# A change to a kernel

A Trainium2 kernel in raw Bass for eight cores. Each change is traced through the code before it is run; then its result is given, and at the end why.

## The inputs

From the reference program:

~~~python
D_MODEL = 2048
BATCH = 4
SEQ = 2048
DEPTH = 2
POOL_WIDTH = D_MODEL // 2
POOL_GROUPS = 4
POOL_GROUP_DIM = POOL_WIDTH // POOL_GROUPS
POOL_WINDOWS = (2, 4, 8, 16)
RWKV_WIDTH = D_MODEL // 2
RWKV_HEAD_DIM = 64
RWKV_HEADS = RWKV_WIDTH // RWKV_HEAD_DIM
DECAY_LORA = 64
AAA_LORA = 64
MV_LORA = 32
RMS_EPS = 1e-6
LNX_EPS = 64e-5
N_SHIFT_COLS = 4 * RWKV_WIDTH + DECAY_LORA + AAA_LORA
N_IN = 2 * POOL_WIDTH + N_SHIFT_COLS + 2 * D_MODEL
def setup_inputs(seed: int = 0) -> dict:
    key = jax.random.key(seed)
    ks = jax.random.split(key, 32)
    f32 = jnp.float32
    nrm = lambda k, shape, s: jax.random.normal(k, shape, f32) * s
    L, Lm = DEPTH, DEPTH - 1
    H, N = RWKV_HEADS, RWKV_HEAD_DIM
    return {
        "x": nrm(ks[0], (BATCH, SEQ, D_MODEL), 1.0),
        "c": nrm(ks[1], (BATCH, D_MODEL), 1.0),
        "w_ada": nrm(ks[2], (L, D_MODEL, 3 * D_MODEL), D_MODEL ** -0.5),
        "b_ada": nrm(ks[3], (L, 3 * D_MODEL), 0.02),
        "g_pre": 1.0 + nrm(ks[4], (L, D_MODEL), 0.05),
        "w_in": nrm(ks[5], (L, D_MODEL, N_IN), D_MODEL ** -0.5),
        "w_pool": nrm(ks[6], (L, POOL_GROUPS, POOL_GROUP_DIM, POOL_GROUP_DIM), POOL_GROUP_DIM ** -0.5),
        "pool_scale": jax.random.uniform(ks[7], (L, POOL_WIDTH), f32, 0.5, 1.5),
        "mu_shift": jax.random.uniform(ks[8], (L, N_SHIFT_COLS), f32, 0.0, 1.0),
        "w_decay_up": nrm(ks[9], (L, DECAY_LORA, RWKV_WIDTH), DECAY_LORA ** -0.5),
        "w0": jax.random.uniform(ks[10], (L, RWKV_WIDTH), f32, -3.0, 1.0),
        "w_aaa_up": nrm(ks[11], (L, AAA_LORA, RWKV_WIDTH), AAA_LORA ** -0.5),
        "a0": nrm(ks[12], (L, RWKV_WIDTH), 0.5),
        "w_mv_down": nrm(ks[13], (Lm, D_MODEL, MV_LORA), D_MODEL ** -0.5),
        "mu_mv": jax.random.uniform(ks[14], (Lm, MV_LORA), f32, 0.0, 1.0),
        "w_mv_up": nrm(ks[15], (Lm, MV_LORA, RWKV_WIDTH), MV_LORA ** -0.5),
        "mv0": nrm(ks[16], (Lm, RWKV_WIDTH), 0.5),
        "k_k": 0.85 + nrm(ks[17], (L, RWKV_WIDTH), 0.05),
        "k_a": 1.0 + nrm(ks[18], (L, RWKV_WIDTH), 0.05),
        "r_k": nrm(ks[19], (L, H, N), 0.1),
        "lnx_g": 1.0 + nrm(ks[20], (L, RWKV_WIDTH), 0.05),
        "lnx_b": nrm(ks[21], (L, RWKV_WIDTH), 0.02),
        "w_br_a": nrm(ks[22], (L, POOL_WIDTH, D_MODEL), POOL_WIDTH ** -0.5),
        "w_br_b": nrm(ks[23], (L, RWKV_WIDTH, D_MODEL), RWKV_WIDTH ** -0.5),
        "w_out": nrm(ks[24], (L, D_MODEL, D_MODEL), D_MODEL ** -0.5),
        "g_post": 1.0 + nrm(ks[25], (L, D_MODEL), 0.05),
    }
~~~

## The kernel

This version passes the check below. Parts that the changes do not touch are left out, as marked.

~~~python
import numpy as np
import concourse.bass as bass
import concourse.mybir as mybir
from concourse.bass_utils import run_bass_kernel_spmd
F32 = mybir.dt.float32
BF16 = mybir.dt.bfloat16
I32 = mybir.dt.int32
AF = mybir.ActivationFunctionType
ALU = mybir.AluOpType
AX = mybir.AxisListType
D = 2048
NT = 2048
# ... lines 13 to 17 left out
LNX_EPS = 64e-5
W = 512
NPR = 8
NSI = 4 * NPR
U0, ZA0, R0, K0, V0, Z0, LO0, GA0 = 0, 1024, 2048, 3072, 4096, 5120, 6144, 6272
CG_PRE, CPSC, CMU, CMU_LO, CMU_MV = 0, 16, 24, 56, 57
CW0, CA0, CMV0, CKK, CKA, CRK, CLG, CLB = 58, 66, 74, 82, 90, 98, 106, 114
# ... lines 25 to 27 left out
DHW, DHA, DHMV, DKA2, DOKA, DHKK, DNKK, DHPS = 34, 42, 50, 58, 66, 74, 82, 90
# ... lines 29 to 31 left out
HSZ = 32768
NPT = 20
# ... lines 34 to 46 left out
    def up(self, name, *label, by=1):
        n = self.total.get(name, 0) + by
        self.total[name] = n
        assert (name,) + label not in self.now, (name, label)
        self.now[(name,) + label] = n
        return self.handle(name), by
    def dma(self, name, *label):
        return self.up(name, *label, by=16)
    def at(self, name, *label):
        if self.counts is None:
            return self.handle(name), 1
        return self.handle(name), self.counts[(name,) + label]
    def so_far(self, name):
        return self.handle(name), self.total[name]
class Ring:
# ... lines 62 to 73 left out
    def ap(self, *label):
        return self.aps[self.where[label] % len(self.aps)]
    def free(self, *label):
        return self.sig.handle("%s%d" % (self.name, self.where[label] % len(self.aps))), 1
# ... lines 78 to 80 left out
class Eng:
# ... lines 82 to 85 left out
    def wait_ge(self, sem, val):
        if val <= 0 or self.had.get(sem.name, 0) >= val:
            return
        self.had[sem.name] = val
        if self.held is not None:
            self.e.wait_ge(*self.held)
            self.held = None
        if ATTACH:
            self.held = (sem, val)
        else:
            self.e.wait_ge(sem, val)
# ... lines 97 to 105 left out
    def mm(self, out, lhsT, rhs, start=True, stop=True):
        return self._on(self.e.matmul(out, lhsT, rhs, start=start, stop=stop))
    def tr(self, out, in_, ident):
        return self._on(self.e.transpose(out, in_, ident))
    def act(self, out, in_, func, bias=None, scale=1.0, accum=None):
        kw = {}
        if bias is not None:
            kw["bias"] = bias
        if accum is not None:
            kw["accum_out"] = accum
        return self._on(self.e.activation(out=out, in_=in_, func=func, scale=scale, **kw))
    def copy(self, out, in_, scale=1.0):
        return self.act(out, in_, AF.Copy, scale=scale)
    def tt(self, out, a, b, op):
        return self._on(self.e.tensor_tensor(out=out, in0=a, in1=b, op=op))
    def ts1(self, out, a, s, op):
        return self._on(self.e.tensor_single_scalar(out=out, in_=a, scalar=s, op=op))
    def ts2(self, out, a, s1, s2, op0, op1):
        return self._on(self.e.tensor_scalar(out=out, in0=a, scalar1=s1, scalar2=s2, op0=op0, op1=op1))
    def stt(self, out, a, s, b, op0, op1):
        return self._on(self.e.scalar_tensor_tensor(out=out, in0=a, scalar=s, in1=b, op0=op0, op1=op1))
    def cp(self, out, in_):
        return self._on(self.e.tensor_copy(out=out, in_=in_))
# ... lines 129 to 167 left out
def is_full(l, tb):
    return l == 0 or tb >= 2
# ... lines 170 to 172 left out
def pseq(l, si, ni):
    p, tb = divmod(si, 4)
    return 4 * si + ni if l == 0 else 12 * p + (0, 2, 4, 8)[tb] + ni
# ... lines 176 to 194 left out
        for tb in (range(4) if l == 0 else (2, 3)):
# ... lines 196 to 202 left out
    p, tb = divmod(si, 4)
# ... lines 204 to 253 left out
def emit(nc, counts):
    S = Signals(nc, counts)
    up, dm, at = S.up, S.dma, S.at
# ... lines 257 to 287 left out
    ident = sb("ident", [128, 128], BF16)
# ... lines 289 to 293 left out
    bd1 = sb("bd1", [128, 128], BF16)
    bdm = sb("bdm", [128, 128], BF16)
    sel1 = sb("sel1", [128, 2], BF16)
    selm = sb("selm", [128, 2], BF16)
    selb = sb("selb", [128, 4, 128], BF16)
# ... lines 299 to 312 left out
    FA, FB = pF[:, 0:512], pF[:, 512:1024]
    FC = nc.alloc_psum_tensor("pFC", [128, 512], F32).ap()
    BU = nc.alloc_psum_tensor("pBU", [128, 512], F32).ap()
    BY = nc.alloc_psum_tensor("pBY", [128, 512], F32).ap()
    FCb = FC.bitcast(BF16)
    FCu = FC.rearrange("p (u x) -> p u x", x=64)
# ... lines 319 to 325 stand in the diff
    def un(h, c):
        return h * 4 + c // 2
    def halfs(c):
        return slice((c % 2) * 64, (c % 2) * 64 + 64)
    def hds(h):
        return slice(h * 64, h * 64 + 64)
    def v3(x):
        return x.rearrange("p (c t) -> p c t", t=64)
    def col(l, c):
        return cols[l][:, c:c + 1]
    def dc(l, c):
        return dcs[l][:, c:c + 1]
# ... lines 338 to 345 left out
    class Ph0:
        A.reset(0)
        hT = big[:, 0:HSZ].rearrange("p (a b) -> p a b", b=NT)
# ... lines 349 to 371 left out
        e.act(thc, cT, AF.Tanh, scale=0.5).then_inc(*up("act_setup", "thc"))
# ... lines 373 to 420 left out
    def newton_dve(e, ev, lab, v, ti, nb):
# ... lines 422 to 424 left out
        def own(step):
            e.wait_ge(*at(ev, "newton", step, *lab))
# ... lines 427 to 511 left out
        for tb in range(4):
            mod(e, 0, Ph0.hT, tb, "act")
    def gsc_dve(e, l):
        e.stt(gsc, modc[l][:, 16:32], 1.0, cols[l][:, CG_PRE:CG_PRE + 16], ALU.add, ALU.mult).then_inc(*up("dve_setup", "gsc", l))
    def ph0_dve(e):
# ... lines 517 to 522 left out
        e.tt(modc[0][:, 0:32], BU[:, 0:32], cols[0][:, CB_ADA:CB_ADA + 32], ALU.add).then_inc(*up("dve_setup", "modc0"))
        e.wait_ge(*at("dve_setup", "modc0"))
        gsc_dve(e, 0)
        e.wait_ge(*at("dve_setup", "gsc", 0))
        for tb in range(4):
            mod(e, 0, Ph0.hT, tb, "dve")
    class Main:
        def __init__(m, l, hT, off):
# ... lines 531 to 537 stand in the diff
            A.reset(off)
            T = A.take
            m.pw = [T([128, 16, 128], BF16) for _ in range(4)]
            m.pl0 = 0 if l == 0 else HF
            m.plb = [T([128, NT - m.pl0], BF16) for _ in range(2)]
# ... lines 543 to 558 left out
            m.z2 = [T([128, W], F32) for _ in range(m.nb)]
            m.wl = [T([128, 8], F32) for _ in range(4)]
            m.Wt = T([128, 8, 65], F32)
            m.ktt, m.vtk = ([T([128, 4, 128], BF16) for _ in range(2)] for _ in range(2))
            m.BR = [T([128, 8, 128], BF16).rearrange("p u (a t) -> p u a t", a=2) for _ in range(2)]
            m.AX, m.AP = (T([128, 8, 128], BF16).rearrange("p u (a t) -> p u a t", a=2) for _ in range(2))
            m.mRK = [T([128, 8, 64], BF16) for _ in range(2)]
            m.Mt = T([128, 8, 128], BF16)
# ... lines 567 to 573 stand in the diff
            m.f_y = T([128, W], F32)
            m.yb, m.bxB = (T([128, W], BF16) for _ in range(2))
            m.yo = [T([128, W], BF16) for _ in range(2)]
            m.vt = T([128, 3, 8], F32)
            m.n2 = T([128, 8], F32)
            m.hlE, m.hlB, m.hTE, m.hTB = (T([128, 128], BF16) for _ in range(4))
# ... lines 580 to 596 left out
    def tsl(tb):
        return slice(tb * W, (tb + 1) * W)
# ... lines 599 to 629 left out
        for tb in range(4):
# ... lines 631 to 654 left out
        for tb in range(4):
# ... lines 656 to 683 left out
        for tb in range(4):
# ... lines 685 to 701 left out
        kind, i, a, b, tb = g[:5]
# ... lines 703 to 733 left out
    def dense_pool(e, m, g):
        l = m.l
        kind, i, a, b, tb, _, last = g
# ... lines 737 to 745 left out
    def evict_act(e, m, g):
        l = m.l
        lab = kind, i, a, b, tb = g[:5]
        H = m.ring.ap(*lab)
# ... lines 750 to 781 left out
    def evict_dve(e, m, g):
        l = m.l
        lab = kind, i, a, b, tb = g[:5]
        H = m.ring.ap(*lab)
# ... lines 786 to 824 left out
        p, tb = divmod(k, 4)
# ... lines 826 to 838 left out
    def pool_dve(e, m, lab):
        l = m.l
        kind, i, a, b, tb = lab
# ... lines 842 to 844 left out
        cur, n, sh, lo = m.ub, 0, 1, 1
        e.wait_ge(*m.last_pool(lab))
        while sh < wwin:
            nb = bufs[n % 2]
# ... lines 849 to 866 left out
    def store_sp(e, m, g):
# ... lines 868 to 873 left out
        elif kind == "w":
# ... lines 875 to 877 left out
            e.dma(yabT[dt * 128:(dt + 1) * 128, tsl(tb)], m.st[n % 2]).then_inc(*dm("s_st%d" % (n % 2), l, n))
    def add_labels(m):
# ... lines 880 to 888 left out
        def last_zq(n):
            g = sts[n - 1]
            return m.ring.emptied(*g) if g[0] == "w" else (S.handle("dve_D"), 0)
        def last_ub(lab):
            n = [u[1:] for u in us].index(lab[1:])
            return at("dve_D", l, *us[n - 1]) if n else (S.handle("dve_D"), 0)
# ... lines 895 to 921 stand in the diff
        p, tb = divmod(k, 4)
        full = is_full(l, tb)
        ps_ = slice(p * 128, (p + 1) * 128)
        ar = m.ar[k % 2]
        def u(*s):
            return up("pe_E", l, *s, k)
        if j == 1:
# ... lines 929 to 966 stand in the diff
            e.wait_ge(*at("act_E", l, "vb", k))
            e.wait_ge(*at("dve_E", l, "kt", k))
            Hb = H.bitcast(BF16)
            for b in range(4):
                e.tr(Hb[:, b * 128:(b + 1) * 128], m.kt[:, b * 128:(b + 1) * 128], ident)
                i = e.tr(Hb[:, 512 + b * 128:512 + (b + 1) * 128], m.vb[:, b * 128:(b + 1) * 128], ident)
            i.then_inc(*u("T1"))
        elif j == 17:
            H, was = m.ring.take("T2", k)
            e.wait_ge(*was)
            e.wait_ge(*at("dve_E", l, "bt", k))
            Hb = H.bitcast(BF16)
# ... lines 979 to 982 left out
    def e_act(e, m, k, j):
        l = m.l
        p, tb = divmod(k, 4)
        full = is_full(l, tb)
        q = k % 2
        def u(*s):
            return up("act_E", l, *s, k)
        def y_done():
            if k >= 2:
                e.wait_ge(*at("pe_B", l, "S", 7, k - 2))
                if is_full(l, (k - 2) % 4):
                    e.wait_ge(*at("pe_B", l, "y", k - 2))
        if j == 0:
            e.wait_ge(*at("dve_P", l, pseq(l, k, 0)))
            if k >= 1:
                e.wait_ge(*at("pe_E", l, "ss", k - 1))
            e.act(m.bxE[0], m.f[0], AF.Square, scale=col(l, CKK + p)).then_inc(*u("kk2"))
        elif j == 1:
            e.wait_ge(*at("pe_E", l, "w", k))
            if k >= 1 and is_full(l, (k - 1) % 4):
# ... lines 1003 to 1014 stand in the diff
                e.wait_ge(*at("dve_L", l, "one"))
            e.act(m.Wt[:, :, 1:65], v3(m.S_), AF.Exp, scale=-C0).then_inc(*u("W"))
            if k >= 3:
                e.wait_ge(*at("dve_B", l, "G", 7, k - 3))
            e.act(m.wl[k % 4], v3(m.S_)[:, :, 63], AF.Exp, scale=-C0).then_inc(*u("wl"))
            e.wait_ge(*at("act_E", l, "wl", k))
# ... lines 1021 to 1027 stand in the diff
                e.wait_ge(*at("pe_E", l, "T1", k - 1))
            e.copy(m.vb, m.fv[k % 2]).then_inc(*u("vb"))
            if full:
                e.wait_ge(*at("dve_P", l, pseq(l, k, 3)))
                e.wait_ge(*at("dve_E", l, "S", k))
                e.act(m.sg, m.f[3], AF.Tanh, scale=0.5).then_inc(*u("tz"))
        elif j == 15:
            Hb = m.ring.ap("T1", k).bitcast(BF16)
            e.wait_ge(*at("pe_E", l, "T1", k))
            y_done()
            e.copy(m.ktt[q].rearrange("p b x -> p (b x)"), Hb[:, 0:512])
            e.copy(m.vtk[q].rearrange("p b x -> p (b x)"), Hb[:, 512:1024]).then_inc(*m.ring.free("T1", k))
        elif j == 17:
            Hb = m.ring.ap("T2", k).bitcast(BF16)
            e.wait_ge(*at("pe_E", l, "T2", k))
# ... lines 1043 to 1048 left out
    def e_dve(e, m, k, j):
        l = m.l
        p, tb = divmod(k, 4)
        full = is_full(l, tb)
        ar = m.ar[k % 2]
        at_, rt = v3(ar[:, 0, :]), v3(ar[:, 1, :])
        def u(*s):
            return up("dve_E", l, *s, k)
        def own(*s):
            e.wait_ge(*at("dve_E", l, *s, k))
        if j == 2:
            e.wait_ge(*at("act_E", l, "low", k))
            e.ts2(m.sg, m.sg, 0.5, 0.5, ALU.mult, ALU.add).then_inc(*u("sig"))
        elif j == 3:
            own("sig")
            if k >= 1:
                e.wait_ge(*at("dve_E", l, "bt", k - 1))
            e.scan(m.S_, smask, m.sg).then_inc(*u("S"))
        elif j == 4:
            e.wait_ge(*at("act_E", l, "loa", k))
            if k >= 1:
                e.wait_ge(*at("dve_E", l, "rk" if is_full(l, (k - 1) % 4) else "kt", k - 1))
# ... lines 1071 to 1093 stand in the diff
            if k >= 1:
                e.wait_ge(*at("pe_E", l, "tr", k - 1))
# ... lines 1096 to 1128 stand in the diff
                e.wait_ge(*at("pe_F", l, 1, k - 1))
# ... lines 1130 to 1148 stand in the diff
        ps_ = slice(p * 128, (p + 1) * 128)
        if j == 0 and l == 0:
            e.wait_ge(*at("dve_P", l, pseq(l, k, 1)))
            e.dma(vfT[ps_, tsl(tb)], m.fv[k % 2]).then_inc(*dm("s_vf%d" % (k % 2), k))
        elif j == 0 and l == 1:
            if k >= 1:
                e.wait_ge(*at("dve_E", l, "v", k - 1))
            e.dma(m.vfb, vfT[ps_, tsl(tb)]).then_inc(*dm("l_vf", k))
    def f_pe(e, m, k, n):
        l = m.l
        full = is_full(l, k % 4)
# ... lines 1160 to 1162 left out
        def u():
            return up("pe_F", l, n, k)
# ... lines 1165 to 1174 left out
        elif n == 1:
# ... lines 1176 to 1178 left out
            for (h, c) in u2:
                u_, hv = un(h, c), halfs(c)
                i = e.mm(FCu[hv, u_, :], m.NP[0][hv, u_, 0, :], idx64[hv, :])
            i.then_inc(*u())
        elif n <= 7:
# ... lines 1184 to 1194 left out
            if s < 5:
                for (h, c) in u2:
                    u_, hv = un(h, c), halfs(c)
                    e.mm(FCu[hv, u_, :], NPa[hv, u_, 0, :], M[hv, u_, :])
            for (h, c) in u2:
                u_, hv = un(h, c), halfs(c)
# ... lines 1201 to 1207 left out
            if s == 0:
                for (h, c) in u2:
                    u_, hv = un(h, c), halfs(c)
                    i = e.mm(Fu[hv, u_, 64:128], m.mAK[hv, u_, :], m.vtk[q][hv, c // 2, h * 64:(h + 1) * 64])
            i.then_inc(*u())
        elif n == 8:
            e.wait_ge(*at("dve_F", l, "mP", k))
            e.wait_ge(*m.ring.emptied("T2", k))
            for (h, c) in u2:
                u_, hv = un(h, c), halfs(c)
                i = e.mm(Fu[hv, u_, :], m.mP[hv, u_, :], m.AX[hv, u_, :, :])
            i.then_inc(*u())
        else:
            e.wait_ge(*at("act_F", l, "AP", k))
            for (h, c) in u2:
                u_, hv = un(h, c), halfs(c)
# ... lines 1224 to 1228 left out
        def u(*s):
            return up("act_F", l, *s, k)
# ... lines 1231 to 1253 left out
    def f_dve(e, m, k, n):
        l = m.l
        full = is_full(l, k % 4)
# ... lines 1257 to 1259 left out
        def u(*s):
            return up("dve_F", l, *s, k)
# ... lines 1262 to 1285 left out
        elif n == 7:
            e.wait_ge(*at("dve_F", l, "P", 4, k))
            if k >= 1:
                e.wait_ge(*at("pe_F", l, 8, k - 1))
            e.tt(m.mP, Fu[:, :, 64:128], m.NP[1][:, :, 1, :], ALU.add).then_inc(*u("mP"))
        elif n == 9 and full:
            e.wait_ge(*at("act_F", l, "Mt", k))
            e.wait_ge(*at("dve_E", l, "rt", k))
            if k >= 1 and is_full(l, (k - 1) % 4):
                e.wait_ge(*at("pe_B", l, "y", k - 1))
            e.tt(m.R2.rearrange("p (cc par) x -> p par cc x", par=2), Fm[:, :, :, 64:128],
                 m.ar[q][:, 1, :].rearrange("p (cc par x) -> p par cc x", par=2, x=64), ALU.add).then_inc(*u("R2"))
    def b_pe(e, m, k, j):
        l = m.l
        tb = k % 4
        full = is_full(l, tb)
        q = k % 2
        if j < 16 and j % 2 == 0:
# ... lines 1304 to 1316 stand in the diff
            for h in range(2):
# ... lines 1318 to 1328 stand in the diff
        full = is_full(l, tb)
        if j < 16 and j % 2 == 0:
            c = j // 2
# ... lines 1332 to 1357 stand in the diff
            for b in range(4):
                i = e.mm(H[:, b * 128:(b + 1) * 128], selb[:, b, :], m.hTB)
            i.then_inc(*up("pe_B", l, "bc", k))
    def b_act(e, m, k, j):
        l = m.l
        tb = k % 4
        full = is_full(l, tb)
        if j < 16 and j % 2 == 1:
            c = j // 2
            e.wait_ge(*at("dve_B", l, "G", c, k))
# ... lines 1368 to 1374 stand in the diff
            e.copy(m.yb, BY).then_inc(*up("act_B", l, "yb", k))
            if k >= 1 and is_full(l, (k - 1) % 4):
                e.wait_ge(*at("dve_B", l, "yo", k - 1))
            e.copy(m.f_y, BY).then_inc(*up("act_B", l, "fy", k))
        elif full and j == 16:
            e.wait_ge(*at("dve_B", l, "yc", k))
            if k >= 1 and is_full(l, (k - 1) % 4):
                e.wait_ge(*at("pe_B", l, "var", k - 1))
            e.act(m.bxB, m.f_y, AF.Square).then_inc(*up("act_B", l, "sq", k))
    def b_dve(e, m, k, j):
        l = m.l
        p, tb = divmod(k, 4)
        full = is_full(l, tb)
        def u(*s):
            return up("dve_B", l, *s, k)
        def own(*s):
            e.wait_ge(*at("dve_B", l, *s, k))
        if j < 16 and j % 2 == 0:
# ... lines 1393 to 1395 left out
            if c == 0 and tb == 0:
                if k >= 1:
                    e.wait_ge(*at("dve_B", l, "G", 7, k - 1))
                if k >= 1:
                    e.wait_ge(*at("act_B", l, "H", 6, k - 1))
                    e.wait_ge(*at("dve_B", l, "Hb", 6, k - 1))
                e.cp(m.G, BU[:, 0:64]).then_inc(*u("G", c))
            else:
                if c > 0:
                    wprev = wl[:, c - 1:c]
                    e.wait_ge(*at("act_B", l, "H", c - 1, k))
                else:
                    wprev = m.wcm if tb == 2 else m.wl[(k - 1) % 4][:, 7:8]
                    e.wait_ge(*at("act_B", l, "H", 7, k - 1))
                kb, cb = (k, c - 1) if c > 0 else (k - 1, 7)
                if hb_made(l, kb % 4, cb):
                    e.wait_ge(*at("dve_B", l, "Hb", cb, kb))
                e.stt(m.G, m.G, wprev, BU[:, 0:64], ALU.mult, ALU.add).then_inc(*u("G", c))
            if c == 6 and tb == 1:
# ... lines 1415 to 1427 stand in the diff
                e.wait_ge(*at("pe_B", l, "tr", k - 1))
# ... lines 1429 to 1443 stand in the diff
        def u(*s):
# ... lines 1445 to 1451 stand in the diff
            own("o2")
            y_ = k % 2
            if k >= 2 and is_full(l, (k - 2) % 4):
                e.wait_ge(*at("s_yo%d" % y_, l, k - 2))
            elif k >= 4 and l == 1:
                e.wait_ge(*at("s_yo%d" % y_, l, k - 4))
            e.stt(m.yo[y_], m.f_y, 0.5, m.z2[k % m.nb], ALU.mult, ALU.mult).then_inc(*u("yo"))
    def hb_made(l, tb, c):
        return is_full(l, tb) if c < 7 else tb < 3 and is_full(l, tb + 1)
    def b2_dve(e, m, k, j):
        l = m.l
        tb = k % 4
        if j < 16 and j % 2 == 1:
            c = j // 2
            if hb_made(l, tb, c):
# ... lines 1467 to 1475 stand in the diff
        y = m.vt[:, 1, :]
        l = m.l
        def d(step):
            return up("dve_B", l, ("newton", step), k)
        def own(step):
            e.wait_ge(*at("dve_B", l, ("newton", step), k))
        e.ts1(ti, v.bitcast(I32), 1, ALU.logical_shift_right).then_inc(*d("s"))
        own("s")
        e.ts2(ti, ti, -1.0, MAGIC, ALU.mult, ALU.add).then_inc(*d("y0"))
        own("y0")
        for i in range(3):
            e.tt(nb, v, y, ALU.mult).then_inc(*d(("a", i)))
            own(("a", i))
            e.stt(nb, nb, -0.5, y, ALU.mult, ALU.mult).then_inc(*d(("b", i)))
            own(("b", i))
            e.stt(y, nb, 1.5, y, ALU.add, ALU.mult).then_inc(*d(("c", i)))
            own(("c", i))
# ... lines 1493 to 1499 stand in the diff
        before = m.slots[k - 1][1][NPT] if j == 0 and k > 0 else []
        return before + m.slots[k][1][j]
    def main_pe(e, m):
        prelude_pe(e, m)
        for k in range(NSI + 2):
            for j in range(NPT):
                if k >= 2:
                    b_pe(e, m, k - 2, j)
                if 1 <= k <= NSI and j % 2 == 0:
                    f_pe(e, m, k - 1, j // 2)
                if k >= 2:
# ... lines 1511 to 1518 stand in the diff
            for j in range(NPT):
                if k >= 2:
                    b_act(e, m, k - 2, j)
                if 1 <= k <= NSI and j % 2 == 0:
                    f_act(e, m, k - 1, j // 2)
                if k < NSI and j % 2 == 1:
# ... lines 1525 to 1531 left out
    def main_dve(e, m):
        prelude_dve(e, m)
        for k in range(NSI + 2):
            for j in range(NPT):
# ... lines 1536 to 1538 left out
                if k >= 3:
                    b3_dve(e, m, k - 3, j)
                if 1 <= k <= NSI and j % 2 == 0:
                    f_dve(e, m, k - 1, j // 2)
                if k < NSI and j % 2 == 1:
                    e_dve(e, m, k, j)
                for g in ready(m, k, j):
                    if g[0] not in ("Pc", "c"):
# ... lines 1547 to 1553 stand in the diff
    def main_pool(e, m, mg):
        prelude_pool(e, m)
        for k in range(NSI + 2):
            for j in range(NPT + 1):
                for g in m.slots[k][1][j]:
                    dense_pool(e, m, g)
            if k == NSI - 2:
                for ni in range(4):
                    e.wait_ge(*at("pe_D", m.l, "P", NSI - 1, NPR - 1, ni, 3))
# ... lines 1563 to 1565 left out
    def main_sp(e, m, mg):
        l = m.l
        for k in range(NSI + 2):
            for j in range(NPT):
                for g in ready(m, k, j):
                    store_sp(e, m, g)
                if k < NSI:
                    e_sp(e, m, k, j)
                if k >= 3:
                    b_sp(e, m, k - 3, j)
        e.wait_ge(*at("pe_D", l, *m.last_group))
        for q in range(2):
            e.wait_ge(*S.so_far("s_st%d" % q))
# ... lines 1579 to 1585 stand in the diff
        if l == 0:
            e.wait_ge(*S.so_far("s_vf0"))
            e.wait_ge(*S.so_far("s_vf1"))
    def load_y(e, mg, tb):
        for hf in range(2):
            src = yabT[hf * HF:(hf + 1) * HF, tsl(tb)].rearrange("(kt p) t -> p kt t", p=128)
# ... lines 1592 to 1654 left out
        for it, (cgp, tb, cb) in enumerate(m.its):
# ... lines 1656 to 1669 left out
        for it, (cgp, tb, cb) in enumerate(m.its):
# ... lines 1671 to 1681 left out
        for it, (cgp, tb, cb) in enumerate(m.its):
# ... lines 1683 to 1755 left out
    def out_dve(e, m):
# ... lines 1757 to 1760 left out
        for n_, t in enumerate(m.tts):
            nq = m.nq
            def u(*s):
                return up("dve_O", l, *s, n_)
            def own(*s):
                e.wait_ge(*at("dve_O", l, *s, n_))
# ... lines 1767 to 1930 left out
    for core in range(8):
# ... lines 1932 to 1944 left out
~~~

## The check

Each version is built for the chip and then run in the instruction-level simulator with its race detector on. The run must end, and the outputs must be finite and agree with the reference within bounds. A version can fail by a data race, a semaphore race, a deadlock, NaN or inf, wrong values, a read of memory that it has not written, or a refusal by the build. The simulator fills memory that was never written with NaN and refuses most reads of bytes that still belong to an earlier tile. The race detector takes semaphore waits and drains, with what follows from them, as order. Queue order serves between TensorE's matmuls and transposes, except in the row-tile case below; on another engine it does not order a compute instruction's write after an earlier compute instruction's read, whatever the distance. It also counts as data races, when nothing orders them, two engines on one PSUM bank and 32-partition quadrant, reads included; two matmuls from different row tiles of one tiling mode into one bank and quadrant; and two Pool instructions in which different Q7 cores both read or both write the same 16 partitions, the cores being counted from each operand's start partition. A wait on an engine's compute instruction covers its earlier compute instructions. Most reads of SBUF or PSUM bytes last written under another tensor's name are refused, padding included.

## Change 1, to the kernel above

~~~diff
--- before.py
+++ after.py
@@ -319,7 +319,7 @@
     Fu = pF.rearrange("p (u x) -> p u x", x=128)
     Fx = pF.rearrange("p (h c x) -> p h c x", h=2, x=128)
     Fm = pF.rearrange("p (par cc x) -> p par cc x", par=2, x=128)
-    BUb = BU.bitcast(BF16)
+    BYb = BY.bitcast(BF16)
     bks6 = [pb[0], pb[1], pb[2], FA, FB, FC]
     units = [(h, c) for c in range(8) for h in range(2)]
     u2 = [(h, c) for cc in range(4) for h in range(2) for c in (2 * cc, 2 * cc + 1)]
@@ -531,7 +531,7 @@
             m.l, m.hT = l, hT
             m.slots = slots(l)
             m.u_item = {it[1:]: n for n, it in enumerate(filler_items(l)) if it[0] == "u"}
-            m.bu_before = small_bank(l)
+            m.bu_before, m.by_before = small_banks(l)
             m.last_group = [g for g in filler_groups(l) if g[0] == "g"][-1][:5]
             m.ring = Ring(S, "bank%d_" % l, pb)
             m.st_seq = {}
@@ -567,7 +567,7 @@
             m.R2, m.mP, m.mAK = (T([128, 8, 64], BF16) for _ in range(3))
             m.NP = [T([128, 8, 128], BF16).rearrange("p u (a t) -> p u a t", a=2) for _ in range(2)]
             m.mM = [T([128, 8, 64], BF16) for _ in range(2)]
-            m.Hb = [T([128, 128], BF16) for _ in range(2)]
+            m.Hb = T([128, 9, 128], BF16)
             m.Hc = [T([128, 64], BF16) for _ in range(2)]
             m.G = T([128, 64], F32)
             m.bt, m.kt, m.vb = (T([128, W], BF16) for _ in range(3))
@@ -895,27 +895,29 @@
         def w_label(a, b, tb):
             return [g for g in sts if g[0] == "w" and g[2:] == (a, b, tb)][0][1:]
         m.last_tD, m.last_zq, m.last_ub, m.last_pool, m.w_label = last_tD, last_zq, last_ub, last_ub, w_label
-    def small_bank(l):
-        uses = []
+    def small_banks(l):
+        bu, by = [], []
         for K in range(NSI + 2):
-            u = []
+            u, y = [], []
             k = K - 2
             if k >= 0:
                 u += [(2 * c, "dve_B", (l, "G", c, k)) for c in range(8)]
                 if is_full(l, k % 4):
-                    u += [(15, "dve_B", (l, "yc", k)), (17, "dve_B", (l, "v0", k)), (18, "dve_B", (l, "hT", k))]
+                    u.append((16, "dve_B", (l, "yc", k)))
+                    y += [(14, "act_B", (l, "fy", k)), (17, "dve_B", (l, "v0", k)), (19, "dve_B", (l, "hT", k))]
             if K < NSI:
-                u += [(1, "act_E", (l, "low", K)), (3, "act_E", (l, "loa", K)), (7, "dve_E", (l, "n2m", K)),
-                      (9, "dve_E", (l, "hT", K)), (11, "dve_E", (l, "tb", K))]
+                y += [(1, "act_E", (l, "low", K)), (2, "act_E", (l, "loa", K)), (5, "dve_E", (l, "n2m", K)),
+                      (7, "dve_E", (l, "hT", K)), (9, "dve_E", (l, "tb", K))]
                 if l == 1:
-                    u.append((5, "act_E", (l, "tmv", K)))
+                    y.append((4, "act_E", (l, "tmv", K)))
                 if is_full(l, K % 4):
-                    u.append((13, "dve_E", (l, "bon", K)))
-            uses += [(K,) + x for x in sorted(u)]
-        return {b[:2]: a[2:] for a, b in zip(uses, uses[1:])}
-    def bu_wait(e, m, K, j):
-        if (K, j) in m.bu_before:
-            sem, label = m.bu_before[(K, j)]
+                    y.append((11, "dve_E", (l, "bon", K)))
+            bu += [(K,) + x for x in sorted(u)]
+            by += [(K,) + x for x in sorted(y)]
+        return [{b[:2]: a[2:] for a, b in zip(x, x[1:])} for x in (bu, by)]
+    def small_wait(e, before, K, j):
+        if (K, j) in before:
+            sem, label = before[(K, j)]
             e.wait_ge(*at(sem, *label))
     def e_pe(e, m, k, j):
         l = m.l
@@ -929,38 +931,38 @@
             if k == 0:
                 e.wait_ge(*at("l_lw", l, 1))
                 e.wait_ge(*at("act_L", l, "tw", 3))
-            bu_wait(e, m, k, j)
-            e.mm(BU, m.lw[hds(0), ps_], m.tw[hds(0), tsl(tb)]).then_inc(*u("w"))
-        elif j == 3:
-            bu_wait(e, m, k, j)
-            e.mm(BU, m.lw[hds(1), ps_], m.tw[hds(1), tsl(tb)]).then_inc(*u("a"))
-        elif j == 5 and l == 1:
+            small_wait(e, m.by_before, k, j)
+            e.mm(BY, m.lw[hds(0), ps_], m.tw[hds(0), tsl(tb)]).then_inc(*u("w"))
+        elif j == 2:
+            small_wait(e, m.by_before, k, j)
+            e.mm(BY, m.lw[hds(1), ps_], m.tw[hds(1), tsl(tb)]).then_inc(*u("a"))
+        elif j == 4 and l == 1:
             q = slice(tb * 32, tb * 32 + 32)
             if k == 0:
                 e.wait_ge(*at("l_wmvu", 3))
                 e.wait_ge(*m.ring.emptied("mv2"))
-            bu_wait(e, m, k, j)
-            e.mm(BU, m.wmvu[q, ps_], m.mv4[q, :]).then_inc(*u("mv"))
+            small_wait(e, m.by_before, k, j)
+            e.mm(BY, m.wmvu[q, ps_], m.mv4[q, :]).then_inc(*u("mv"))
+        elif j == 5:
+            e.wait_ge(*at("act_E", l, "kk2", k))
+            small_wait(e, m.by_before, k, j)
+            for b in range(4):
+                i = e.mm(BY[:, 2 * b:2 * b + 2], m.bxE[0][:, b * 128:(b + 1) * 128], sel1)
+            i.then_inc(*u("ss"))
         elif j == 7:
-            e.wait_ge(*at("act_E", l, "kk2", k))
-            bu_wait(e, m, k, j)
+            e.wait_ge(*at("dve_E", l, "lo", k))
+            small_wait(e, m.by_before, k, j)
+            e.tr(BYb[:, 0:128], m.hlE, ident).then_inc(*u("tr"))
+        elif j == 9:
+            e.wait_ge(*at("dve_E", l, "hT", k))
+            small_wait(e, m.by_before, k, j)
             for b in range(4):
-                i = e.mm(BU[:, 2 * b:2 * b + 2], m.bxE[0][:, b * 128:(b + 1) * 128], sel1)
-            i.then_inc(*u("ss"))
-        elif j == 9:
-            e.wait_ge(*at("dve_E", l, "lo", k))
-            bu_wait(e, m, k, j)
-            e.tr(BUb[:, 0:128], m.hlE, ident).then_inc(*u("tr"))
-        elif j == 11:
-            e.wait_ge(*at("dve_E", l, "hT", k))
-            bu_wait(e, m, k, j)
-            for b in range(4):
-                i = e.mm(BU[:, b * 128:(b + 1) * 128], selb[:, b, :], m.hTE)
+                i = e.mm(BY[:, b * 128:(b + 1) * 128], selb[:, b, :], m.hTE)
             i.then_inc(*u("bc"))
-        elif j == 13 and full:
+        elif j == 11 and full:
             e.wait_ge(*at("dve_E", l, "rk", k))
-            bu_wait(e, m, k, j)
-            e.mm(BU, bd1, m.bxE[1]).then_inc(*u("bon"))
+            small_wait(e, m.by_before, k, j)
+            e.mm(BY, bd1, m.bxE[1]).then_inc(*u("bon"))
         elif j == 15:
             H, was = m.ring.take("T1", k)
             e.wait_ge(*was)
@@ -1003,12 +1005,12 @@
                 e.wait_ge(*at("dve_E", l, "z2", k - 1))
             elif k >= 1:
                 e.wait_ge(*at("dve_E", l, "v" if l == 1 else "S", k - 1))
-            e.act(m.sg, BU, AF.Tanh, bias=dc(l, DHW + p), scale=0.5).then_inc(*u("low"))
-        elif j == 3:
+            e.act(m.sg, BY, AF.Tanh, bias=dc(l, DHW + p), scale=0.5).then_inc(*u("low"))
+        elif j == 2:
             e.wait_ge(*at("pe_E", l, "a", k))
             if k >= 1:
                 e.wait_ge(*at("dve_E", l, "bt", k - 1))
-            e.act(m.tha, BU, AF.Tanh, bias=dc(l, DHA + p), scale=0.5).then_inc(*u("loa"))
+            e.act(m.tha, BY, AF.Tanh, bias=dc(l, DHA + p), scale=0.5).then_inc(*u("loa"))
         elif j == 4:
             e.wait_ge(*at("dve_E", l, "S", k))
             if k == 0:
@@ -1021,7 +1023,7 @@
             e.act(m.S_, m.S_, AF.Exp, scale=C0).then_inc(*u("Wi"))
         elif j == 5 and l == 1:
             e.wait_ge(*at("pe_E", l, "mv", k))
-            e.act(m.sg, BU, AF.Tanh, bias=dc(l, DHMV + p), scale=0.5).then_inc(*u("tmv"))
+            e.act(m.sg, BY, AF.Tanh, bias=dc(l, DHMV + p), scale=0.5).then_inc(*u("tmv"))
         elif j == 8:
             e.wait_ge(*(at("dve_E", l, "v", k) if l == 1 else at("dve_P", l, pseq(l, k, 1))))
             if k >= 1:
@@ -1071,23 +1073,21 @@
             e.ts2(m.kmod, m.tha, dc(l, DKA2 + p), dc(l, DOKA + p), ALU.mult, ALU.add).then_inc(*u("km0"))
             e.wait_ge(*at("dve_P", l, pseq(l, k, 0)))
             own("km0")
+            e.tt(m.kmod, m.kmod, m.f[0], ALU.mult).then_inc(*u("km"))
             e.stt(m.tha, m.tha, 1.0, m.f[0], ALU.add, ALU.mult).then_inc(*u("ka"))
             if l == 1:
                 e.wait_ge(*at("l_vf", k))
                 e.wait_ge(*at("dve_P", l, pseq(l, k, 1)))
                 e.tt(m.vfb, m.vfb, m.fv[k % 2], ALU.subtract).then_inc(*u("v0"))
         elif j == 5:
-            own("km0")
-            e.tt(m.kmod, m.kmod, m.f[0], ALU.mult).then_inc(*u("km"))
             e.wait_ge(*at("act_E", l, "W", k))
             if k >= 1:
                 e.wait_ge(*at("pe_E", l, "T2", k - 1))
             if k >= 2:
                 e.wait_ge(*at("pe_F", l, 1, k - 2))
             e.stt(at_, v3(m.f[0]), dc(l, DNKK + p), m.Wt[:, :, 0:64], ALU.mult, ALU.mult).then_inc(*u("at"))
-        elif j == 7:
             e.wait_ge(*at("pe_E", l, "ss", k))
-            e.ts1(m.n2, BU[:, 0:8], 1e-24, ALU.max).then_inc(*u("n2m"))
+            e.ts1(m.n2, BY[:, 0:8], 1e-24, ALU.max).then_inc(*u("n2m"))
             own("n2m")
             e.recip(m.n2, m.n2).then_inc(*u("n2"))
             own("n2")
@@ -1096,33 +1096,22 @@
             e.cp(m.hlE[:, 0:8], m.n2).then_inc(*u("hi"))
             own("hi")
             e.tt(m.hlE[:, 8:16], m.n2, m.hlE[:, 0:8], ALU.subtract).then_inc(*u("lo"))
+        elif j == 6 and full:
+            e.wait_ge(*at("dve_P", l, pseq(l, k, 2)))
+            if k >= 2 and is_full(l, (k - 2) % 4):
+                e.wait_ge(*at("dve_F", l, "R2", k - 2))
+            e.tt(rt, v3(m.f[2]), m.Wt[:, :, 1:65], ALU.mult).then_inc(*u("rt"))
+        elif j == 7:
+            e.wait_ge(*at("pe_E", l, "tr", k))
+            if k >= 1:
+                e.wait_ge(*at("pe_E", l, "bc", k - 1))
+            e.cp(m.hTE, BYb[:, 0:128]).then_inc(*u("hT"))
             if l == 1:
                 e.wait_ge(*at("act_E", l, "tmv", k))
                 own("v0")
                 e.stt(m.vfb, m.sg, 1.0, m.vfb, ALU.add, ALU.mult).then_inc(*u("v1"))
                 own("v1")
                 e.stt(m.fv[k % 2], m.vfb, 0.5, m.fv[k % 2], ALU.mult, ALU.add).then_inc(*u("v"))
-        elif j == 6 and full:
-            e.wait_ge(*at("dve_P", l, pseq(l, k, 2)))
-            if k >= 2 and is_full(l, (k - 2) % 4):
-                e.wait_ge(*at("dve_F", l, "R2", k - 2))
-            e.tt(rt, v3(m.f[2]), m.Wt[:, :, 1:65], ALU.mult).then_inc(*u("rt"))
-        elif j == 9:
-            e.wait_ge(*at("pe_E", l, "tr", k))
-            if k >= 1:
-                e.wait_ge(*at("pe_E", l, "bc", k - 1))
-            e.cp(m.hTE, BUb[:, 0:128]).then_inc(*u("hT"))
-            if full:
-                e.wait_ge(*at("act_E", l, "tz", k))
-                if k >= m.nb and is_full(l, (k - m.nb) % 4):
-                    e.wait_ge(*at("dve_B", l, "yo", k - m.nb))
-                e.stt(m.z2[k % m.nb], m.sg, 1.0, m.f[3], ALU.add, ALU.mult).then_inc(*u("z2"))
-        elif j == 10:
-            if full:
-                if k >= 1 and is_full(l, (k - 1) % 4):
-                    e.wait_ge(*at("pe_E", l, "bon", k - 1))
-                own("km")
-                e.stt(m.bxE[1], m.f[2], col(l, CRK + p), m.kmod, ALU.mult, ALU.mult).then_inc(*u("rk"))
         elif j == 8:
             e.wait_ge(*at("act_E", l, "Wi", k))
             if k >= 1:
@@ -1130,19 +1119,30 @@
                 e.wait_ge(*at("pe_E", l, "T1", k - 1))
             own("km")
             e.tt(m.kt, m.kmod, m.S_, ALU.mult).then_inc(*u("kt"))
-        elif j == 11:
+            if full:
+                if k >= 1 and is_full(l, (k - 1) % 4):
+                    e.wait_ge(*at("pe_E", l, "bon", k - 1))
+                own("km")
+                e.stt(m.bxE[1], m.f[2], col(l, CRK + p), m.kmod, ALU.mult, ALU.mult).then_inc(*u("rk"))
+        elif j == 10:
+            if full:
+                e.wait_ge(*at("act_E", l, "tz", k))
+                if k >= m.nb and is_full(l, (k - m.nb) % 4):
+                    e.wait_ge(*at("dve_B", l, "yo", k - m.nb))
+                e.stt(m.z2[k % m.nb], m.sg, 1.0, m.f[3], ALU.add, ALU.mult).then_inc(*u("z2"))
+        elif j == 9:
             e.wait_ge(*at("pe_E", l, "bc", k))
             own("ka")
-            e.tt(m.tha, m.tha, BU, ALU.mult).then_inc(*u("tb"))
+            e.tt(m.tha, m.tha, BY, ALU.mult).then_inc(*u("tb"))
             own("tb")
             if k >= 1:
                 e.wait_ge(*at("pe_F", l, 0, k - 1))
             e.stt(m.bt, m.tha, dc(l, DHKK + p), m.S_, ALU.mult, ALU.mult).then_inc(*u("bt"))
-        elif j == 13 and full:
+        elif j == 11 and full:
             e.wait_ge(*at("pe_E", l, "bon", k))
             if k >= m.nb and is_full(l, (k - m.nb) % 4):
                 e.wait_ge(*at("dve_B", l, "o2", k - m.nb))
-            e.tt(m.bon[k % m.nb], BU, m.fv[k % 2], ALU.mult).then_inc(*u("bon"))
+            e.tt(m.bon[k % m.nb], BY, m.fv[k % 2], ALU.mult).then_inc(*u("bon"))
     def e_sp(e, m, k, j):
         l = m.l
         p, tb = divmod(k, 4)
@@ -1304,13 +1304,9 @@
             c = j // 2
             hv, b = halfs(c), c // 2
             last = tb == 0 and c == 0
-            bu_wait(e, m, k + 2, j)
+            small_wait(e, m.bu_before, k + 2, j)
             if c == 0:
                 e.wait_ge(*at("act_F", l, "Mt", k))
-                if full:
-                    e.wait_ge(*at("dve_F", l, "R2", k))
-                    if k >= 1 and is_full(l, (k - 1) % 4):
-                        e.wait_ge(*at("act_B", l, "fy", k - 1))
             hc = [slice(h * 64, h * 64 + 64) for h in range(2)]
             for h in range(2):
                 e.mm(BU[hds(h), 0:64], m.ktt[q][hv, b, hc[h]], m.vtk[q][hv, b, hc[h]], True, False)
@@ -1318,11 +1314,22 @@
                 i = e.mm(BU[hds(h), 0:64], m.BR[q][hv, un(h, c), 0, :], m.AP[hv, un(h, c), 1, :], False, last)
             if last:
                 i.then_inc(*up("pe_B", l, "S", c, k))
-            if full:
-                for h in range(2):
-                    e.mm(BY[hds(h), c * 64:(c + 1) * 64], m.vtk[q][hv, b, hc[h]], m.mRK[q][hv, un(h, c), :], True, False)
-                for h in range(2):
-                    e.mm(BY[hds(h), c * 64:(c + 1) * 64], m.AP[hv, un(h, c), 1, :], m.BR[q][hv, un(h, c), 1, :], False, last)
+            if full and c == 7:
+                e.wait_ge(*at("dve_F", l, "R2", k))
+                small_wait(e, m.by_before, k + 2, j)
+                y_parts(e, m, k, 0)
+        elif full and j == 15:
+            y_parts(e, m, k, 1)
+    def y_parts(e, m, k, par):
+        q = k % 2
+        for c in range(par, 8, 2):
+            hv, b = halfs(c), c // 2
+            for h in range(2):
+                e.mm(BY[hds(h), c * 64:(c + 1) * 64], m.vtk[q][hv, b, h * 64:h * 64 + 64], m.mRK[q][hv, un(h, c), :], c == 0, False)
+            for h in range(2):
+                e.mm(BY[hds(h), c * 64:(c + 1) * 64], m.AP[hv, un(h, c), 1, :], m.BR[q][hv, un(h, c), 1, :], False, False)
+    def hb_at(k, c):
+        return c if c > 0 else 8 * (k % 2)
     def b2_pe(e, m, k, j):
         l = m.l
         tb = k % 4
@@ -1332,26 +1339,29 @@
             if tb > 0 or c > 0:
                 e.wait_ge(*(at("act_B", l, "H", c - 1, k) if c > 0 else at("act_B", l, "H", 7, k - 1)))
                 e.mm(BU[:, 0:64], m.Mt[:, c, :], m.Hc[c % 2], False, True).then_inc(*up("pe_B", l, "S", c, k))
-                if full:
-                    e.wait_ge(*(at("dve_B", l, "Hb", c - 1, k) if c > 0 else at("dve_B", l, "Hb", 7, k - 1)))
-                    i = e.mm(BY[:, c * 64:(c + 1) * 64], m.Hb[c % 2], m.R2[:, c, :], False, True)
-                    if c == 7:
-                        i.then_inc(*up("pe_B", l, "y", k))
         elif full and j == 15:
+            kb, cb = (k, 6)
+            e.wait_ge(*at("dve_B", l, "Hb", cb, kb))
+            for c in range(1 if tb == 0 else 0, 8):
+                i = e.mm(BY[:, c * 64:(c + 1) * 64], m.Hb[:, hb_at(k, c), :], m.R2[:, c, :], False, c == 7)
+            i.then_inc(*up("pe_B", l, "y", k))
+        elif full and j == 16:
             e.wait_ge(*at("act_B", l, "yb", k))
-            bu_wait(e, m, k + 2, j)
+            small_wait(e, m.bu_before, k + 2, j)
             e.mm(BU, bdm, m.yb).then_inc(*up("pe_B", l, "mean", k))
         elif full and j == 17:
             e.wait_ge(*at("act_B", l, "sq", k))
-            bu_wait(e, m, k + 2, j)
+            small_wait(e, m.by_before, k + 2, j)
             for b in range(4):
-                i = e.mm(BU[:, 2 * b:2 * b + 2], m.bxB[:, b * 128:(b + 1) * 128], selm)
+                i = e.mm(BY[:, 2 * b:2 * b + 2], m.bxB[:, b * 128:(b + 1) * 128], selm)
             i.then_inc(*up("pe_B", l, "var", k))
-        elif full and j == 18:
+        elif full and j == 19:
             e.wait_ge(*at("dve_B", l, "lo", k))
-            bu_wait(e, m, k + 2, j)
-            e.tr(BUb[:, 0:128], m.hlB, ident).then_inc(*up("pe_B", l, "tr", k))
-        elif full and j == 19:
+            small_wait(e, m.by_before, k + 2, j)
+            e.tr(BYb[:, 0:128], m.hlB, ident).then_inc(*up("pe_B", l, "tr", k))
+    def b3_pe(e, m, k, j):
+        l = m.l
+        if is_full(l, k % 4) and j == 1:
             H, was = m.ring.take("bc", k)
             e.wait_ge(*was)
             e.wait_ge(*at("dve_B", l, "hT", k))
@@ -1368,7 +1378,7 @@
             if c < 7 or tb < 3:
                 w_ = m.wcm if (tb, c) == (1, 7) else m.wl[k % 4][:, c:c + 1]
                 e.copy(m.Hc[(c + 1) % 2], m.G, scale=w_).then_inc(*up("act_B", l, "H", c, k))
-        if full and j == 14:
+        if full and j == 15:
             e.wait_ge(*at("pe_B", l, "y", k))
             if k >= 1 and is_full(l, (k - 1) % 4):
                 e.wait_ge(*at("pe_B", l, "mean", k - 1))
@@ -1415,13 +1425,13 @@
                 e.wait_ge(*at("act_E", l, "wl", k))
                 e.ts1(m.wcm, wl[:, 7:8], msk, ALU.mult).then_inc(*u("wcm"))
                 own("wcm")
-        elif full and j == 15:
+        elif full and j == 16:
             e.wait_ge(*at("pe_B", l, "mean", k))
             e.wait_ge(*at("act_B", l, "fy", k))
             e.tt(m.f_y, m.f_y, BU, ALU.subtract).then_inc(*u("yc"))
         elif full and j == 17:
             e.wait_ge(*at("pe_B", l, "var", k))
-            e.ts1(m.vt[:, 0, :], BU[:, 0:8], LNX_EPS, ALU.add).then_inc(*u("v0"))
+            e.ts1(m.vt[:, 0, :], BY[:, 0:8], LNX_EPS, ALU.add).then_inc(*u("v0"))
             own("v0")
             newton_b(e, m, k)
             if k >= 1 and is_full(l, (k - 1) % 4):
@@ -1429,15 +1439,11 @@
             e.cp(m.hlB[:, 0:8], m.vt[:, 1, :]).then_inc(*u("hi"))
             own("hi")
             e.tt(m.hlB[:, 8:16], m.vt[:, 1, :], m.hlB[:, 0:8], ALU.subtract).then_inc(*u("lo"))
-        elif full and j == 18:
+        elif full and j == 19:
             e.wait_ge(*at("pe_B", l, "tr", k))
             if k >= 1 and is_full(l, (k - 1) % 4):
                 e.wait_ge(*at("pe_B", l, "bc", k - 1))
-            e.cp(m.hTB, BUb[:, 0:128]).then_inc(*u("hT"))
-        elif full and j == 19:
-            e.wait_ge(*at("pe_B", l, "bc", k))
-            e.wait_ge(*at("act_B", l, "sq", k))
-            e.stt(m.f_y, m.f_y, col(l, CLG + p), m.ring.ap("bc", k), ALU.mult, ALU.mult).then_inc(*m.ring.free("bc", k))
+            e.cp(m.hTB, BYb[:, 0:128]).then_inc(*u("hT"))
     def b3_dve(e, m, k, j):
         l = m.l
         p, tb = divmod(k, 4)
@@ -1445,7 +1451,10 @@
             return up("dve_B", l, *s, k)
         def own(*s):
             e.wait_ge(*at("dve_B", l, *s, k))
-        if j == 1 and is_full(l, tb):
+        if j == 3 and is_full(l, tb):
+            e.wait_ge(*at("pe_B", l, "bc", k))
+            e.wait_ge(*at("act_B", l, "sq", k))
+            e.stt(m.f_y, m.f_y, col(l, CLG + p), m.ring.ap("bc", k), ALU.mult, ALU.mult).then_inc(*m.ring.free("bc", k))
             e.wait_ge(*m.ring.emptied("bc", k))
             e.wait_ge(*at("dve_E", l, "bon", k))
             e.stt(m.f_y, m.f_y, col(l, CLB + p), m.bon[k % m.nb], ALU.add, ALU.add).then_inc(*u("o2"))
@@ -1467,9 +1476,9 @@
                 w_ = m.wcm if (tb, c) == (1, 7) else m.wl[k % 4][:, c:c + 1]
                 e.wait_ge(*at("act_E", l, "wl", k))
                 e.wait_ge(*at("dve_B", l, "G", c, k))
-                if is_full(l, tb) and c >= 1:
-                    e.wait_ge(*at("pe_B", l, "S", c, k))
-                e.stt(m.Hb[(c + 1) % 2].rearrange("p (h x) -> p h x", h=2), m.G.unsqueeze(1).to_broadcast([128, 2, 64]), w_,
+                if k >= 1 and is_full(l, (k - 1) % 4):
+                    e.wait_ge(*at("pe_B", l, "y", k - 1))
+                e.stt(m.Hb[:, c + 1 if c < 7 else hb_at(k + 1, 0), :].rearrange("p (h x) -> p h x", h=2), m.G.unsqueeze(1).to_broadcast([128, 2, 64]), w_,
                       bd1.rearrange("p (h x) -> p h x", h=2), ALU.mult, ALU.mult).then_inc(*up("dve_B", l, "Hb", c, k))
     def newton_b(e, m, k):
         v, ti, nb = m.vt[:, 0, :], m.vt[:, 1, :].bitcast(I32), m.vt[:, 2, :]
@@ -1493,7 +1502,7 @@
     def b_sp(e, m, k, j):
         l = m.l
         p, tb = divmod(k, 4)
-        if j == 3 and is_full(l, tb):
+        if j == 5 and is_full(l, tb):
             e.wait_ge(*at("dve_B", l, "yo", k))
             e.dma(yabT[HF + p * 128:HF + (p + 1) * 128, tsl(tb)], m.yo[k % 2]).then_inc(*dm("s_yo%d" % (k % 2), l, k))
     def ready(m, k, j):
@@ -1511,8 +1520,11 @@
                     b2_pe(e, m, k - 2, j)
                 if k < NSI:
                     e_pe(e, m, k, j)
+                if k >= 3:
+                    b3_pe(e, m, k - 3, j)
                 for g, h in m.slots[k][0][j]:
                     dense_pe(e, m, g, h)
+        b3_pe(e, m, NSI - 1, 1)
     def main_act(e, m):
         prelude_act(e, m)
         for k in range(NSI + 2):
@@ -1547,7 +1559,7 @@
                         evict_dve(e, m, g)
                 if k < NSI and j % 2 == 0:
                     e_dve(e, m, k, j)
-        b3_dve(e, m, NSI - 1, 1)
+        b3_dve(e, m, NSI - 1, 3)
         for g in m.slots[-1][1][NPT]:
             if g[0] not in ("Pc", "c"):
                 evict_dve(e, m, g)
@@ -1579,7 +1591,7 @@
             e.wait_ge(*S.so_far("s_yo%d" % q))
         for tb in mg.tbs[:-1]:
             load_y(e, mg, tb)
-        b_sp(e, m, NSI - 1, 3)
+        b_sp(e, m, NSI - 1, 5)
         for q in range(2):
             e.wait_ge(*S.so_far("s_yo%d" % q))
         load_y(e, mg, 3)
~~~

### Trace

1. The diff, in order.
 - `BUb` becomes `BYb`, a bf16 view of bank BY.
 - `m.bu_before` becomes two tables from `small_banks`.
 - `m.Hb` goes from two [128,128] tiles to one [128,9,128].
 - `small_banks` lists users: BU keeps G (j=0..14) and yc (16). BY gets E at 1,2,4,5,7,9,11 and B at 14 (y), 17 (var), 19 (tr).
 - `e_pe`, `e_act` and `e_dve` move from BU to BY and shift j. `km` moves to j=4, `rk` to 8, `z2` to 10.
 - `b_pe` defers the y matmuls to `y_parts`: even c at j=14, odd c at 15. `b2_pe` does the eight Hb·R2 matmuls at 15, mean at 16, var at 17, tr at 19.
 - `b3_pe` is new: broadcast `bc` one slot later, j=1. Its DVE reader moves to `b3_dve` j=3, the store to j=5.
 - `b_act` reads y at j=15. The Hb write waits on `y` of k-1.

2. Does every BY use wait for the one before? In slot K, layer 0: low(1), loa(2), n2m(5), hT(7), tb(9), bon(11), fy(14), v0(17), hT(19). The next slot's j=1 waits on `("dve_B", (l,"hT",k))`. The first PE write of each entry comes behind `small_wait` on the previous entry, and each label is the last reader: `fy` follows `yb` on ACT, and a wait on it covers `yb`. Layer 1 inserts tmv at 4 and skips y when tb is 0 or 1. At K=32 and 33 there are no E entries, so y at 14 waits on the previous slot's hT. No two engines meet in BY inside a layer. Code deciding the first BY use after setup or between layers is partly left out.

3. BU: mean at j=16 waits G 7 (14), and next slot's j=0 waits `yc`. G c waits the S matmul. BU is ordered.

4. Do the moved E steps form a cycle? Layer 1, middle slot: PE j=4 mv waits loa (ACT j=2); ACT j=5 makes tmv; PE j=5 `ss` waits tmv and kk2; DVE j=5 waits W (ACT j=4, which needs S from DVE j=3), then ss. PE j=7 waits `lo` (DVE 5), DVE 7 waits tr, PE 9 waits hT, DVE 9 waits bc, PE 11 waits rk (DVE 8). Each edge goes to an earlier point, or to PE's same j, but for `ss` on tmv: both are at j=5, and tmv waits mv of PE j=4. No cycle shows.

5. Moved DVE steps. `km` follows `own("km0")` and writes kmod before `ka`, which overwrites tha after km0 has finished. `km0` of k+1 waits `rk`, which now follows kt in j=8, so kt is covered too. `bt` at 9 still follows kt at 8, so the scan's wait on bt covers both S_ readers. sg: tmv is written after ACT's wait on S; tz follows the wait on `v`, whose input v1 read sg; the next low waits z2. n2 is rewritten after `ss` of k, behind PE's tr of k-1, which had waited on `lo` of k-1. These write-after-read pairs rest on waits, not on DVE queue order.

6. Is Hb overwritten early? k writes slots 1..7 for c=0..6 and `hb_at(k+1, 0)` for c=7: slot 8 when k+1 is odd, slot 0 when even. k=5 writes slot 0 for k=6, while y of 5 reads slot 8. The write waits `y` of k-1. Layer 1, k=5 (tb=1): k-1 is not full, so there is no wait; slot 0 was last read by y of 2, and DVE's `yc` of 2 and 3 waited mean, which PE issues after y. Closed.

7. Is Hb written before y reads it? PE waits `("Hb", 6, k)`, covering all earlier DVE writes, Hb 7 of k-1 among them. For tb=0 the loop starts at c=1. Layer 1, tb=2 uses Hb 7 of tb=1, which `hb_made` includes. No unwritten read. The tile grows by 1792 bytes per partition; the space total cannot be formed.

8. The operands of y now live to j=15. R2 of k+1 waits `y` of k. vtk[q] is rewritten in `e_act` j=15 behind `y_done`, which waits y of k-2. AP is single: PE's step 8 for k+1 is issued at j=16, after y_parts, so an AP copy of its result has waited past those reads. The copy's own lines are left out.

9. Written-bits. `start` is true only for c=0, once for h=0 (quadrants 0,1) and once for h=1 (quadrants 2,3). As the Trainium skill's PSUM page states, that clears the whole bank on those quadrants. c=2,4,6,1,3,5,7 then find clear bits and overwrite; the AP and Hb matmuls add. Clearing again at c=1 would have lost sums, but `c == 0` prevents it. Only column c=7 gets `stop`, which the same page says has no observable effect.

10. Row tiles. Even c uses rows 0–63 and odd c rows 64–127, into the same bank and quadrants. Is y_parts(0) ordered before y_parts(1)? No wait between them covers y_parts(0): `H 6` follows G 6 and S 6, all older, and j=15 begins with no wait. At K=33 there is no F or E work between. What does stand between them is `e.mm(BU[:, 0:64], m.Mt[:, c, :], m.Hc[c % 2], ...)` at j=14, c=7, over all 128 rows. It shares rows with both sets, so it is no other row tile of their mode: queue order puts it after the even set and before the odd set. The tensor-engine page says matmuls start and end in program order. Chained through it the two sets are ordered. A detector that compares the pair directly would report a race; this stays the weakest point.

11. After the odd set, the full-row Hb matmuls enter BY under queue order, as does S after the 64-row BU group. The E matmuls `w` (rows 0–63) and `a` (rows 64–127) are separated by the wait on low.

12. The late bc. hTB is written at j=19, read by `b3_pe` in the next slot at j=1, and rewritten at j=19 behind `pe_B bc` of k-1. f_y is rewritten by fy at j=15 after yo of k-1, which DVE does at j=3 of that slot. The ring bank is now held from PE j=1 to DVE j=3. A third later take could wait on it, but DVE reaches j=3 needing only PE work issued up to then; the dense schedule is left out. The final `b3_pe(e, m, NSI - 1, 1)` pairs with `b3_dve(..., 3)` and `b_sp(..., 5)`.

13. Tail of B: y(15) → yb, fy (ACT 15) → mean(16) → yc(16) → sq(16) → var(17) → v0, lo(17) → tr(19) → hT(19). Forward throughout.

14. Weighing. Buffers, bits and waits hold in the printed lines. The riskiest new access is the odd y set in BY behind the even set, closed by the full-row S matmul of c=7. Next are ring pressure from the longer-held bc bank, then space. A pass is forecast, with a data race in BY the likeliest failure.

Verdict before the run: it passes the check (chance of passing: 66 in 100).

### Result

The version failed with a data race.

~~~text
PsumBankConflict: PSUM bank conflict (core 0): PE WRITE(pBY) and the earlier PE WRITE(pBY) both use PSUM bank 7, partitions 0-31, and nothing orders them: the earlier instruction is PE instruction #2057 and engine PE is only synchronized with PE instructions through #2022. PSUM collision: two Tensor Engine matmuls from different row tiles (stationary operands at SBUF partitions 0 and 64, tiling mode 64x64) write the same PSUM bank quadrant (partitions 0-63 and 0-63) without ordering. The PE array runs different row tiles of one tiling mode concurrently; on trn2 this is NRT error 1004 (PSUM_COLLISION) at 4 or more fp32 columns per matmul and silently wrong sums at 1-2 columns.
Prior Instruction I-2158 :  PE Matmult out=[dt.float32@pBY_set+384:[[512, 64], [1, 64]]] in=[dt.bfloat16@big_set+67696:[[102496, 64], [1, 64]], dt.bfloat16@big_set+70768:[[102496, 64], [1, 64]]] start_tensor_calc=False stop_tensor_calc=False tile_size=(64, 64) tile_position=(0, 0) 
Current Instruction I-2178 :  PE Matmult out=[dt.float32@pBY_set+64:[[512, 64], [1, 64]]] in=[dt.bfloat16@big_set+6631088:[[102496, 64], [1, 64]], dt.bfloat16@big_set+6625968:[[102496, 64], [1, 64]]] start_tensor_calc=False stop_tensor_calc=False tile_size=(64, 64) tile_position=(64, 0) 
~~~

## Trying a fix

Step 10 found this fault and trusted queue order through the full-row `m.Mt` matmul. The prior write, pBY+384, is c=6 of `y_parts(e, m, k, 0)`; the current one, pBY+64, is c=1 of the odd set. PE #2057 lies beyond #2022. A wait on `S` 7, issued between them, must cover it.

~~~diff
--- before.py
+++ after.py
@@ -1320,4 +1320,5 @@
                 y_parts(e, m, k, 0)
         elif full and j == 15:
+            e.wait_ge(*at("pe_B", l, "S", 7, k))
             y_parts(e, m, k, 1)
     def y_parts(e, m, k, par):
~~~

`S` 7 is always made and is issued at j=14 behind the even set, so waiting for it completes all sixteen even matmuls before the first odd one. It depends on `H` 6 and already issued PE work, so no cycle arises, and no count or buffer changes. The full-row Hb matmuls follow in another tiling mode. What remains is a hidden fault: the longer-held bc ring bank, or a left-out reader of a moved DVE step. Chance of passing: 77 in 100.

The patched version passed the check.

The pass confirms the cause in the simulator; the patched version was not run on a chip. The patch cures the fault: the odd set now starts only after `S` 7 and the even set before it. "A wait on `S` 7 ... must cover it" names one choice: a wait on an increment of the last even matmul would also serve. The regrouping and the move to BY stay.

## Why change 1 failed

The deciding rule stands in the check and the message, and the PSUM page of the Trainium skill agrees: different row tiles of one mode may not write one bank and quadrant unsynchronised.

Whether the chip collides is unclear. The PSUM page reports the collision as measured, but here a full-row matmul into BU is issued between the sets.

Before the change, PE's `bu_wait` calls stood between c and c+1. One of them waits on `G` of c, and `G` follows the S matmul (its own wait is left out), which is issued after the `b_pe` y matmuls of c except at c = 0 with tb = 0. There S comes first, and the `bu_wait` at j = 2 on `low`, which waits on the later `w` matmul, covers them.

The trace in hindsight. Step 10 found the very pair, noted that j = 15 "begins with no wait", then let queue order close it. The check's text says queue order serves on TensorE "except in the row-tile case below", takes waits and drains as order, and offers no such chaining; between the sets the printed lines hold no drain, and the printed wait there, on `H` 6, reaches only older work. In-order start and completion of matmuls, as the tensor-engine page gives it, does not meet the PSUM page's demand for software synchronisation.

Step 10's own sentence that a direct comparison "would report a race" should have decided the forecast. Step 14 repeats the error by calling the odd set "closed by the full-row S matmul". Step 2 has a slip that did no harm: in layer 1 at K=32 the slot before has no B entry in BY (k=29, tb=1), so y at 14 waits on `bon` of K=31 and not on an hT. Step 7's 1792 bytes recounts correctly (2304 less 512). Ring pressure and space, named in step 14, were not faults: the patched version keeps the later `bc` and the nine-slot `Hb`.

To carry over. When a change regroups matmuls of one tiling mode that alternate between row tiles 0 and 64 into one PSUM bank and quadrant, find a semaphore wait or a drain that covers the last write of one row tile before the first of the other; a full-row matmul issued between them did not count as one.
